# A change to a kernel

A Trainium2 kernel in raw Bass. Each change is traced through the code before it is run; then its result is given, and at the end why.

## The inputs

From the reference program:

~~~python
D_MODEL = 1024
BATCH = 1
SEQ = 512
DEPTH = 1
NSA_HEADS = 16
NSA_KV_GROUPS = 2
NSA_HEADS_PER_GROUP = NSA_HEADS // NSA_KV_GROUPS
NSA_HEAD_DIM = 64
CMP_BLOCK = 32
CMP_STRIDE = 16
CMP_HIDDEN = 256
SLC_BLOCK = 64
SLC_TOPN = 16
WINDOW = 512
Q_BLOCK = 128
ROPE_THETA = 500000.0
ROPE_DIM = NSA_HEAD_DIM // 4
FORCED_SCORE = 1.0e4
RET_HEADS = 8
RET_KEY_DIM = 64
RET_VAL_DIM = 128
RET_CHUNK = 128
RET_ROPE_THETA = 10000.0
D_FF = 2816
EPS = 1e-6
GN_EPS = 1e-5
NEG_INF = -1e30
NSA_Q_W = NSA_HEADS * NSA_HEAD_DIM
NSA_KV_W = NSA_KV_GROUPS * NSA_HEAD_DIM
NSA_GATE_W = 3 * NSA_HEADS
RET_QK_W = RET_HEADS * RET_KEY_DIM
RET_V_W = RET_HEADS * RET_VAL_DIM
IN_WIDTHS = (NSA_Q_W, NSA_KV_W, NSA_KV_W, NSA_KV_W, NSA_KV_W, NSA_KV_W, NSA_KV_W,
             NSA_GATE_W, RET_QK_W, RET_QK_W, RET_V_W, RET_V_W, 2 * D_MODEL)
D_IN = sum(IN_WIDTHS)
CHUNK = 64
D_MIX = D_MODEL
DIFF_HEADS = 4
DIFF_QK_DIM = 64
DIFF_V_DIM = 2 * DIFF_QK_DIM
DIFF_WIDTH = DIFF_HEADS * DIFF_V_DIM
def setup_inputs(seed=0):
    out = dict(first_inputs(seed))
    for name, value in second_inputs(seed + 1).items():
        if name != "x":
            out[name + "_2"] = value
    return out
def setup_inputs(seed=0):
    import zlib
    import numpy as np
    out = dict(_drawn_inputs(seed))
    spreads = {}
    factors = {'ffn1_norm': 5.458,
     'mix_norm': 4.074,
     'cmp_pos_emb': 3.727,
     'ret_gn_gain': 8.0,
     'ffn2_norm': 7.522,
     'final_norm': 2.933,
     'rel_bias_2': 3.162,
     'ada_b_2': 4.879,
     'norm_g_2': 3.673,
     'diff_q_norm_2': 8.0,
     'diff_k_norm_2': 8.0,
     'diff_lambda_2': 5.944,
     'diff_sub_norm_2': 4.576,
     'mla_q_a_norm_2': 8.0,
     'mla_kv_a_norm_2': 8.0,
     'w_uq_2': 3.551,
     'w_uk_2': 3.914,
     'mla_q_norm_2': 8.0,
     'mla_k_norm_2': 8.0}
    for name, (base, spread) in spreads.items():
        noise = np.random.default_rng([zlib.crc32(name.encode()), seed]).standard_normal(out[name].shape)
        drawn = base * np.exp(spread * noise) if base else spread * noise
        out[name] = __import__('jax').numpy.asarray(drawn.astype(out[name].dtype))
    for name, factor in factors.items():
        out[name] = (out[name] * factor).astype(out[name].dtype)
    return out
~~~

## The kernel

This version passes the check below. Parts that the changes do not touch are left out, as marked.

~~~python
from contextlib import ExitStack
import math
import numpy as np
import concourse.bass as bass
from concourse import mybir
F32 = mybir.dt.float32
F32R = mybir.dt.float32r
BF16 = mybir.dt.bfloat16
I32 = mybir.dt.int32
ALU = mybir.AluOpType
ACT = mybir.ActivationFunctionType
AX = mybir.AxisListType.X
P = 128
S = 512
D = 1024
KD = D // P
NT = S // P
# ... lines 18 to 23 left out
HEADS = 16
# ... lines 25 to 27 left out
NCP = 32
# ... lines 29 to 42 left out
C_ID, C_ONE = 0, 128
# ... lines 44 to 50 left out
(G_F1, G_MIX, G_F2, G_FIN, G_N2, G_GN) = (8 * i for i in range(6))
G_DQ, G_DK, G_SUB, G_QA, G_KVA, G_QN, G_QP, G_KN, G_KP, G_LAM = 48, 49, 50, 51, 53, 54, 55, 56, 57, 58
G_C, G_ADAB, G_MOD, G_EPS, G_GNEPS, G_MISC, G_RST = 64, 72, 96, 124, 125, 126, 132
# ... lines 54 to 97 left out
def build(nc, A, out):
    ctx = ExitStack()
    with ctx:
        ctx.enter_context(nc.allow_non_contiguous_dma(reason="short vectors of one number a feature"))
        names = {}
        def sem(name):
            if name not in names:
                names[name] = ctx.enter_context(nc.semaphore(name))
            return names[name]
        base = [16512]
        def at(name, shape, dt, offset=None):
            size = int(np.prod(shape[1:])) * 4
            if offset is None:
                offset = base[0]
                base[0] += (size + 31) // 32 * 32
            assert offset + size <= 229344, (name, offset + size)
            return nc.alloc_sbuf_tensor_at(name, shape, dt, offset=offset)
        cst = at("cst", [P, C_END], F32)
        col = at("col", [P, G_END], F32)
# ... lines 117 to 124 left out
        ARENA = base[0]
        KB = 1024
# ... lines 127 to 130 left out
        ada_sum = at("ada_sum", [P, 3 * D], F32, ARENA + 50 * KB)
        ada_w = [at(f"ada_w{i}", [P, 3 * D // 2], F32, ARENA + 62 * KB + i * 6 * KB) for i in range(3)]
# ... lines 133 to 146 left out
        xin = at("xin", [P, NT, D], F32, ARENA)
        xsq = at("xsq", [P, D], F32, ARENA + 84 * KB)
# ... lines 149 to 238 left out
        diff_out = [diff[:, i, :] for i in range(4)]
        gate_out = [at(f"gate_out{i}", [P, S], F32, ARENA + (60 + 2 * i) * KB) for i in range(2)]
        z_hi = at("z_hi", [P, KD, S], F32R, ARENA + 16 * KB)
# ... lines 242 to 248 stand in the diff
        ones = cst[:, C_ONE:C_ONE + P]
        slabs = []
        first_slab, first_acc = {}, {}
# ... lines 252 to 254 left out
        def stage(name, items, accs):
            first_slab[name] = len(slabs)
# ... lines 257 to 266 left out
        def ffn_slabs(f):
            wg, wu = rows(A[f + "_w_gate"][0]), rows(A[f + "_w_up"][0])
            wd = rows(A[f + "_w_down"][0])
# ... lines 270 to 280 left out
        wi = rows(A["w_in"][0])
# ... lines 282 to 287 left out
        wna, wnr = rows(A["w_branch_nsa"][0]), rows(A["w_branch_ret"][0])
        items = []
        for m in range(KD):
            items.append(([(0, 8, 0, P, wi[:, :, W_GM + m * P:W_GM + (m + 1) * P]),
                           (8, 16, 0, P, wna[:, :, m * P:(m + 1) * P])], 16, P))
            items.append(([(0, 8, 0, P, wi[:, :, W_GM + D + m * P:W_GM + D + (m + 1) * P]),
                           (8, 16, 0, P, wnr[:, :, m * P:(m + 1) * P])], 16, P))
        stage("merge", items, 32)
        stage("wout", [cols_slab(rows(A["w_out"][0]), (c, c + 256)) for c in range(0, D, 256)], 8)
        ffn_slabs("ffn2")
        wa, wz = rows(A["ada_w_2"][0]), rows(A["w_in_2"][0])
        stage("cq", [cols_slab(wz, (Z_CQ, Z_CKV)), cols_slab(wz, (Z_CKV, Z_KR), (Z_KR, Z_G), (Z_KR, Z_G))], 4)
        stage("dqa", [cols_slab(wz, (c, c + 256)) for c in range(Z_DQ, Z_DQ + 768, 256)], 6)
        wuq = A["w_uq_2"][0].rearrange("(k p) (h e) -> p k h e", p=P, h=4)
# ... lines 302 to 304 left out
        stage("ukv", [([(0, 1, 0, 512, rows(A["w_uk_2"][0])), (1, 2, 0, 512, rows(A["w_uv_2"][0]))], 2, 512)], 8)
        stage("dv", [cols_slab(wz, (c, c + 256)) for c in range(Z_DV, Z_CQ, 256)], 8)
        stage("zg", [cols_slab(wz, (Z_G + c, Z_G + c + 256)) for c in (512, 768, 0, 256)], 8)
        wo2 = rows(A["w_out_2"][0])
        stage("wout2", [cols_slab(wo2[:, k:k + 4, :], (c, c + 512), kt=4) for c in (0, 512) for k in (4, 0)], 8)
        stage("end", [], 0)
        names_in_order = list(first_slab)
        spare = (first_slab["zg"] + 1) % 2
# ... lines 313 to 324 left out
        for i, name in enumerate(names_in_order):
            s1 = first_slab[names_in_order[i + 1]] if i + 1 < len(names_in_order) else len(slabs)
            a1 = first_acc[names_in_order[i + 1]] if i + 1 < len(names_in_order) else n_acc[0]
            ns = s1 - first_slab[name]
# ... lines 329 to 334 left out
            _, kt, w = slabs[s]
            return buf[:, 0:kt * w].rearrange("p (k w) -> p k w", k=kt)
        s_raw = [sem(f"w_landed{i}") for i in range(2)]
        s_hi, s_lo, s_used = sem("w_hi_ready"), sem("w_lo_ready"), sem("w_used")
# ... lines 339 to 345 stand in the diff
        VECS = [(g, rows_of(v)) for g, v in (
            (G_F1, A["ffn1_norm"][0]), (G_MIX, A["mix_norm"][0]), (G_F2, A["ffn2_norm"][0]), (G_FIN, A["final_norm"]),
            (G_N2, A["norm_g_2"][0]), (G_C, A["c_2"][0]), (G_ADAB, A["ada_b_2"][0]), (G_QA, A["mla_q_a_norm_2"][0]),
            (G_KVA, A["mla_kv_a_norm_2"][0]), (G_SUB, A["diff_sub_norm_2"][0]),
            (G_QN, A["mla_q_norm_2"][0, 0:128]), (G_KN, A["mla_k_norm_2"][0, 0:128]))]
        VECS += [(G_GN, A["ret_gn_gain"][0]), (G_LAM + 4, rows_of(A["mla_q_a_norm_2"][0]))]
        HALF_VECS = [(G_DQ, row_of(A["diff_q_norm_2"][0])), (G_DK, row_of(A["diff_k_norm_2"][0])),
                     (G_QP, row_of(A["mla_q_norm_2"][0, 128:192])), (G_KP, row_of(A["mla_k_norm_2"][0, 128:192])),
                     (G_LAM, A["diff_lambda_2"][0])]
# ... lines 355 to 376 left out
        def _(sp):
            def load(dst, src, name):
                sp.dma_start(dst, src).then_inc(sem(name), 16)
            def load_x(half):
                q = slice(half * D // 2, (half + 1) * D // 2)
                for t in range(NT):
                    load(xin[:, t, q], A["x"][0, t * P:(t + 1) * P, q], f"xin_landed{half}")
            count = {}
            early, late = {}, {}
            for i in range(10):
                src = qT[:, i, :] if i < 8 else kv_s[:, i - 8, :]
                tile = i if i < 8 else i + 2
                (late if tile % 2 else early).setdefault(first_slab["qk"] + tile // 2, []).append((src, 8, first_acc["qk"] + tile + 1))
            for i in range(8):
                (late if i % 2 else early).setdefault(first_slab["rqk"] + i // 2, []).append(((rq, rk)[i // 4][:, i % 4, :], 32, first_acc["rqk"] + i + 1))
            late[first_slab["cq"] + 1] = [(ckr[:, 1, :], 32, first_acc["cq"] + 4)]
            late[first_slab["uq"]] = [(qm[:, j, :], 32, first_acc["uq"] + j + 1) for j in (4, 5)]
            def swap_halves(src, half, evacuated):
                r = count.get("swaps", 0)
                count["swaps"] = r + 1
                sp.wait_ge(acc_free, evacuated)
                if r in swap_used:
                    sp.wait_ge(sem("rope_done"), swap_used[r])
                for b in (0, 64):
                    for o in (0, half):
                        sp.dma_start(swap_buf(r)[b + o:b + o + half, :], src[b + half - o:b + 2 * half - o, :]).then_inc(sem(f"swap_landed{r % 2}"), 16)
            load(cst[:, 0:2 * P], A["consts"][:, 0:2 * P], "ident_landed")
            load_x(0)
            for s, (parts, kt, w) in enumerate(slabs):
# ... lines 406 to 409 left out
                if s == 2:
                    for g, v in VECS[1:]:
                        load(vrow[g:g + v.shape[0], :], v, "vec_landed")
                    for g, v in HALF_VECS:
                        for r0 in (0, 64):
                            load(vrow[g:g + v.shape[0], r0:r0 + 64], v, "vec_landed")
                    load(cst[:, 2 * P:], A["consts"][:, 2 * P:], "const_landed")
                if s >= 2:
                    sp.wait_ge(s_hi, s - 1)
                    sp.wait_ge(s_lo, s - 1)
                v = slab_view(w_raw[s % 2], s)
                for k0, k1, c0, c1, src in parts:
                    dst = v[:, k0:k1, c0:c1]
                    if len(src.shape) == 3 and src.shape[1] == 4 and k1 - k0 == 1:
                        dst = v[:, k0, c0:c1].rearrange("p (h e) -> p h e", h=4)
                    sp.dma_start(dst, src).then_inc(s_raw[s % 2], 16)
                for tile in early.get(s - 3, []):
                    swap_halves(*tile)
                if 3 <= s < 19:
                    i = s - 3
                    if i >= 3:
                        sp.wait_ge(sem("ada_used"), i - 2)
                    load(ada_w[i % 3][:, :], wa[:, i // 2, 1536 * (i % 2):1536 * (i % 2) + 1536], f"ada_landed{i % 3}")
                if s == first_slab["qk"] + 1:
                    sp.wait_ge(acc_full, first_acc["qk"])
                    load(pos_tok[:, :], A["cmp_pos_emb"][0].rearrange("(c j) d -> c (j d)", j=2), "pos_tok_landed")
                    load(w1[:, :, :], A["cmp_k_w1"][0].rearrange("(c p) n -> p c n", p=P), "cmp_landed")
                    for i, n2 in enumerate(("cmp_k_w2", "cmp_v_w2")):
                        for dup in range(2):
                            load(w2[:, i, :, 64 * dup:64 * dup + 64], A[n2][0].rearrange("(c p) n -> p c n", p=P), "cmp_landed")
                if s == first_slab["qk"] + 3:
                    sp.wait_ge(sem("rs_ready"), 2)
                    c0 = 0
                    for buf in w1v:
                        n = buf.shape[1]
                        load(buf[:, :, :], A["cmp_v_w1"][0].rearrange("(c p) n -> p c n", p=P)[:, c0:c0 + n, :], "cmp_landed")
                        c0 += n
                if s == first_slab["zg"] + 1:
                    for i in range(2):
                        sp.wait_ge(sem(f"bias_stored{i}"), 128)
                    for h in range(4):
                        for t in range(NT):
                            if h:
                                sp.wait_ge(sem("nm_ready"), 80 + 4 * h - 3 + t)
# ... lines 454 to 459 stand in the diff
                            sp.wait_ge(sem("o_free"), 8)
                        else:
                            sp.wait_ge(sem("r_m"), 8 * (pair - 1))
                        for h in (2 * pair, 2 * pair + 1):
                            load(dec[h % 4], A["decay"][h], f"dec_landed{h % 4}")
                if s == first_slab["ffn2_up0"] + 2:
                    sp.wait_ge(acc_full, first_acc["ffn2_up0"])
                    load(posi[:, :], A["positions_2"][0:1, :].broadcast_to([P, S]), "pos_landed")
                    load(poci[:, :], A["positions_2"][0].rearrange("(t p) -> p t", p=P), "pos_landed")
                    load(rbt[:, :], A["rel_bias_2"], "pos_landed")
            for i in range(2 * NT):
                cols, t = slice(i // NT * 512, i // NT * 512 + 512), i % NT
                sp.wait_ge(sem("osb_ready"), i + 1)
                sp.dma_start(out[0, t * P:(t + 1) * P, cols], osb[:, t, cols]).then_inc(sem("out_stored"), 16)
            sp.wait_ge(sem("out_stored"), 32 * NT)
        @block.gpsimd
        def _(pool):
            def weigh(u):
# ... lines 478 to 481 left out
                pool.tensor_scalar(p_, p_, mstat[:, u % 2, 6:7], gates[:, t, g0:g0 + 1], ALU.mult, ALU.mult).then_inc(sem("p_ready"), 1)
# ... lines 483 to 491 left out
        def tick(ins, name):
            ins.then_inc(sem(name), 1)
            count[name] = count.get(name, 0) + 1
            return count[name]
        UNITS2 = [(kind, h, t) for kind in (1, 0) for h in range(4) for t in range(NT)]
# ... lines 497 to 505 left out
        def _(act):
# ... lines 507 to 517 left out
            def each_slab(name, tile_work, per_slab, first=0):
                a = first_acc[name]
                i = names_in_order.index(name)
                n = first_slab[names_in_order[i + 1]] - first_slab[name]
# ... lines 522 to 527 left out
            def square(n, k):
                act.wait_ge(acc_free, first_acc[(None, "ffn1_down1", "wout", "ffn2_down1")[n]] + k + 1)
# ... lines 530 to 538 left out
            def high(n, k):
                act.wait_ge(acc_free, first_acc[("xT", "ffn1_down1", "wout")[n]] + k + 1)
# ... lines 541 to 552 left out
            def deviation(n):
# ... lines 554 to 556 left out
                act.activation((std, std, std_w, rsf)[n][:, :], bank[5][:, :], ACT.Sqrt, bias=col[:, G_EPS:G_EPS + 1], scale=1.0 / D).then_inc(sem("nstd"), 1)
            def big_norm(n):
# ... lines 559 to 563 left out
                else:
                    act.wait_ge(sem("gmm"), 1)
                    act.activation(std[:, :], bank[4][:, :], ACT.Sqrt, bias=col[:, G_EPS2:G_EPS2 + 1], scale=1.0 / D).then_inc(sem("token_std"), 1)
# ... lines 567 to 573 left out
            def norm_square(src):
# ... lines 575 to 577 left out
                tick(act.activation(nsq[q % 4][:, :], src, ACT.Square), "ssq")
            def norm_sqrt(sums, batch, parts, scale):
# ... lines 580 to 583 left out
                tick(ins, "sstd")
# ... lines 585 to 601 left out
            act.activation(xstat[:, 1, :], xstat[:, 0, :], ACT.Sqrt, bias=col[:, G_EPS:G_EPS + 1], scale=1.0 / D).then_inc(sem("nstd"), 1)
# ... lines 603 to 645 left out
            def vg(i, a):
                act.wait_ge(sem("rst_ready"), 1)
# ... lines 648 to 650 left out
            def exps(u, b, n, maps, scale):
                act.wait_ge(sem("nm_ready"), attended(u))
# ... lines 653 to 804 left out
            def diff_values(i, a):
                if i == 0:
                    norm_sqrt(22, 1, slice(0, P), col[:, G_ADAB:G_ADAB + 1])
                    act.wait_ge(sem("rst_ready"), 2)
# ... lines 809 to 834 left out
            for v in range(len(UNITS2)):
# ... lines 836 to 840 left out
                if v in (0, 2):
                    act.wait_ge(acc_full, first_acc["zg"])
# ... lines 843 to 848 left out
                norm_square(diff_out[h])
            def zg(i, a):
                if i == 0:
                    norm_sqrt(26, 2, slice(0, P), 1.0 / 128)
# ... lines 853 to 859 stand in the diff
            each_slab("wout2", nothing, 2)
        @block.tensor
        def _(pe):
            slab_at, acc_at = [0], [0]
# ... lines 864 to 912 left out
            def big_norm(n):
                if n == 3:
                    pe.wait_ge(sem("sqg_added"), 6)
                    pe.matmul(bank[4][:, :], ones, sqgsum[:, :], start=True, stop=False)
                    pe.wait_ge(sem("nsqg"), KD)
                    pe.matmul(bank[4][:, :], ones, sqg[(KD - 1) % 2][:, :], start=False, stop=True).then_inc(sem("gmm"), 1)
# ... lines 919 to 921 left out
                pe.matmul(bank[5][:, :], ones, (sqsum_w if n == 2 else sqsum)[:, :], start=True, stop=True).then_inc(sem("nmm"), 1)
            def norm_sum(weights, quarter, start, stop, again=False):
# ... lines 924 to 927 left out
                if not again:
                    tick(ins, "smm")
            def widen(batch, quarter, row, n=1):
# ... lines 931 to 937 left out
                if n == 1:
                    c = 32 * (quarter % 2) + row
                    tick(pe.matmul(wide_bank(j)[:, :], pick[:, c:c + 1].to_broadcast([P, P]), rs_rows[quarter // 2][:, :], start=True, stop=True), "wide_full")
                    return
                for i in range(2):
                    c = 32 * quarter + row + i
                    ins = pe.matmul(wide_bank(j)[64 * i:64 * i + 64, :], ident[r, c:c + 1].to_broadcast([32, 64]), rs[r, :], start=True, stop=True)
                tick(ins, "wide_full")
            pe.wait_ge(sem("ident_landed"), 16)
            pe.wait_ge(sem("f1_landed"), 16)
            pe.transpose(bank[6][:, 0:KD], vrow[G_F1:G_F1 + KD, :], ident[0:KD, 0:KD]).then_inc(sem("cols_full"), 1)
            for k in range(KD):
# ... lines 950 to 954 left out
                for t in range(NT):
                    ins = pe.transpose(o[:, t * P:(t + 1) * P], xin[:, t, k * P:(k + 1) * P], ident)
# ... lines 957 to 978 left out
            def token_std():
                pe.wait_ge(sem("x_inv"), 1)
                pe.wait_ge(sem("x_out"), 4)
                for t in range(NT):
                    ins = pe.matmul(bank[5][:, t * P:(t + 1) * P], xstat[:, 2, t:t + 1].to_broadcast([P, P]), ident, start=t == 0, stop=t == NT - 1)
                ins.then_inc(sem("nmm"), 1)
            def ffn(f, n):
                for half in range(2):
                    for m in range(HALF_F):
# ... lines 988 to 991 left out
                        if f == "ffn2" and half == 0 and m == 3:
                            pe.wait_ge(sem("lam_prod"), 1)
                            pe.matmul(bank[7][:, 0:2], ones, lamt[:, 0:2], start=True, stop=True).then_inc(sem("lam_sum"), 1)
# ... lines 995 to 997 left out
                            pe.matmul(bank[4][:, 4:8], ident[0:32, 31:32].to_broadcast([32, P]), rbt[:, :], start=True, stop=True).then_inc(sem("dcol_full"), 1)
# ... lines 999 to 1003 left out
                        if f == "ffn1" and half == 0 and m == 1:
                            token_std()
                            pe.wait_ge(sem("vec_landed"), 16 * N_VEC_DMAS)
                            pe.transpose(bank[7][:, 0:N_VEC], vrow[:, :], ident[0:N_VEC, 0:N_VEC]).then_inc(sem("cols_full"), 1)
# ... lines 1008 to 1015 stand in the diff
                        hid0 = (0 if f == "ffn1" else KF) + half * HALF_F
                        feature_tile(wh, wl, 0, HALF_F, slice(0, P), (u_hi, u_lo), ready=("hid_ready", hid0) if m == 0 else None)
            ffn("ffn1", 0)
            pe.wait_ge(sem("const_landed"), 16)
            for i in range(6):
# ... lines 1021 to 1025 left out
                for j in range(2):
                    feature_tile(wh, wl, 0, KD, slice(j * P, (j + 1) * P), (h_hi, h_lo))
                    m = 2 * i + j - 1
                    if m == 1:
                        pe.wait_ge(sem("rs_ready"), 2)
# ... lines 1031 to 1036 stand in the diff
                        pe.transpose(bank[6][:, 0:16], pos_tok[:, :], ident[0:16, 0:16]).then_inc(sem("posT_full"), 1)
            a0 = acc_at[0]
            for half in range(2):
                wh, wl = use_slab()
# ... lines 1041 to 1056 left out
            def turn_hidden():
                pe.wait_ge(sem("hid_cmp_ready"), 1)
                for c in range(2):
                    ins = pe.transpose(bank[7][:, 256 + c * P:256 + c * P + P], hid[:, c * P:(c + 1) * P], ident)
# ... lines 1061 to 1087 left out
            def turn(u, blocks, maps):
# ... lines 1089 to 1091 left out
                for i in range(maps):
                    if i:
                        pe.wait_ge(sem("p1_ready"), attended(u))
                    for b in range(blocks):
                        ins = pe.transpose(bank[4 + i][:, b * P:(b + 1) * P], Pm[u % 2][:, i, b * P:(b + 1) * P], ident)
                ins.then_inc(sem("pt_full"), 1)
            def turn1(u):
# ... lines 1099 to 1104 left out
                for j in range(4):
                    ins = pe.transpose(bank[4][:, j * P:(j + 1) * P], sc[t % 2][:, 4 * j:4 * j + 4, :], ident)
# ... lines 1107 to 1259 left out
            def beside():
# ... lines 1261 to 1281 left out
                if slot == 21:
# ... lines 1283 to 1288 left out
                    for t in range(NT):
                        ins = pe.matmul(bank[4][:, t:t + 1], rsx[0:1, t * P:(t + 1) * P], ones[0:1, 0:1], start=True, stop=True)
# ... lines 1291 to 1337 left out
            def scores2(v):
                kind, h, t = UNITS2[v]
                u, q = U0 + v, slice(UNITS2[v][2] * P, UNITS2[v][2] * P + P)
                pe.wait_ge(sem("p_exp"), u - 1)
                if v == 0:
                    pe.wait_ge(acc_free, first_acc["zg"] - 3)
                if t == 0 and kind:
# ... lines 1345 to 1348 left out
                if kind == 0:
# ... lines 1350 to 1359 left out
            def values2(v):
                kind, h, t = UNITS2[v]
# ... lines 1362 to 1366 left out
                for b in range(NT):
                    ins = pe.matmul(o, (dv, vm)[kind][:, b, h * P:(h + 1) * P], PTm[u % 2][:, 0, b * P:(b + 1) * P], start=b == 0, stop=b == NT - 1)
# ... lines 1369 to 1376 left out
            pe.wait_ge(acc_free, first_acc["zg"])
# ... lines 1378 to 1386 left out
            values2(len(UNITS2) - 1)
            pe.wait_ge(sem("pt_evac"), U0 + len(UNITS2))
            def token_rows(b):
                if b >= 2:
# ... lines 1391 to 1401 stand in the diff
                    wh, wl = use_slab()
                feature_tile(wh, wl, 0, KD, slice(i % 2 * P, i % 2 * P + P), (h_hi, h_lo))
                if i == 0:
                    pe.wait_ge(sem("o_free"), 16)
# ... lines 1406 to 1413 left out
                for b in range(2 * i, min(2 * i + 2, N_ROWS)):
# ... lines 1415 to 1434 left out
        def _(dve):
            def done(ins, name="dve_seq"):
                dve.wait_ge(sem(name), tick(ins, name))
# ... lines 1438 to 1463 left out
            def copy_tile(dst, n=S):
                free(dve.tensor_copy(dst, take()[:, 0:n]))
            def scale_tile(dst, n=S):
                free(dve.tensor_mul(dst, take()[:, 0:n], rsx[:, 0:n]))
            def scale_rows(dst, t, n):
                free(dve.tensor_scalar(dst, take()[:, 0:n], col[:, G_RST + t:G_RST + t + 1], None, ALU.mult))
            def low(n, k):
                g = (G_F1, G_MIX, G_F2)[n] + k
                dve.wait_ge(sem("h_hi_ready"), n * KD + k + 1)
                tick(dve.scalar_tensor_tensor(h_lo[:, k, :], x[:, k, :], col[:, g:g + 1], h_hi[:, k, :], ALU.mult, ALU.subtract), "h_ready")
            def add_square(n, k):
                s_, t_ = (sq_w, sqsum_w) if n == 2 else (sq, sqsum)
                dve.wait_ge(sem("dve_seq"), count.get("dve_seq", 0))
# ... lines 1477 to 1493 left out
            def final_tile(k):
                done(dve.scalar_tensor_tensor(x[:, k, :], x[:, k, :], col[:, G_FIN + k:G_FIN + k + 1], rsf[:, :], ALU.mult, ALU.mult))
# ... lines 1496 to 1498 left out
            def final_norm():
                def low3(k):
                    dve.wait_ge(sem("h_hi_ready"), 3 * KD + k + 1)
                    tick(dve.tensor_sub(h_lo[:, k, :], hn[k % 4][:, :], h_hi[:, k, :]), "h_ready")
                dve.wait_ge(sem("token_std"), 1)
                for k in range(KD):
# ... lines 1505 to 1507 left out
                    tick(dve.scalar_tensor_tensor(hn[k % 4][:, :], std[:, :], col[:, G_MOD + k:G_MOD + k + 1], xg[:, k, :], ALU.mult, ALU.add), "hn_ready")
# ... lines 1509 to 1512 left out
                for h in (slice(0, 64), slice(64, P)):
                    done(dve.tensor_copy(pick[h, :], ident[h, h]))
# ... lines 1515 to 1517 left out
            def rope(src, cos, sin, dsts):
# ... lines 1519 to 1523 left out
                for i, (dst, q) in enumerate(dsts):
                    ins = dve.tensor_add(dst, tmp[q[0]:q[1], :], other[q[0]:q[1]])
# ... lines 1526 to 1539 left out
            def scaled(dst, src, g, name="dve_seq"):
                j = count.get("wide_used", 0)
                dve.wait_ge(sem("wide_full"), j + 1)
                done(dve.scalar_tensor_tensor(dst, src, col[:, g:g + 1], wide_bank(j)[:, :], ALU.mult, ALU.mult), "wide_used")
# ... lines 1544 to 1550 left out
            tick(dve.tensor_copy(col[:, G_F1:G_F1 + KD], bank[6][:, 0:KD]), "cols_ready")
# ... lines 1552 to 1559 left out
            for k in range(4, KD):
                dve.wait_ge(sem("h_hi_ready"), k + 1)
                tick(dve.scalar_tensor_tensor(h_lo[:, k, :], bank[k][:, :], col[:, G_F1 + k:G_F1 + k + 1], h_hi[:, k, :], ALU.mult, ALU.subtract), "h_ready")
# ... lines 1563 to 1572 left out
            def modulate(i):
                half = ada_sum[:, 1536 * (i % 2):1536 * (i % 2) + 1536]
# ... lines 1575 to 1577 left out
                if i >= 2:
                    dve.wait_ge(sem("ada_used"), i - 1)
                    tick(dve.scalar_tensor_tensor(half, ada_w[i % 3][:, :], sc_f[:, i // 2:i // 2 + 1], half, ALU.mult, ALU.add), "ada_used")
                else:
                    tick(dve.tensor_scalar(half, ada_w[i % 3][:, :], sc_f[:, 0:1], None, ALU.mult), "ada_used")
            def prepare(m):
                if m == 0:
                    done(dve.memset(lamt[:, :], 0.0))
                    done(dve.memset(col[:, G_ADAB:G_ADAB + 1], 1.0 / 192))
                    for q in range(4):
                        done(dve.memset(col[32 * q:32 * q + 4, G_ADAB:G_ADAB + 1], 1.0 / 64))
# ... lines 1589 to 1591 left out
                if m == 1:
# ... lines 1593 to 1596 left out
                    done(dve.tensor_scalar(lim, lim, 64.0, None, ALU.add))
                if m == 2:
                    a0, a1, a2, a3 = (z[:, :] for z in ang)
                    done(dve.tensor_scalar(a0, posb, cst[:, C_MISC + 1:C_MISC + 2], None, ALU.mult))
                    done(dve.tensor_scalar(a1, a0, 1.0 / (2 * math.pi), None, ALU.mult))
                    done(dve.tensor_scalar(a1, a1, 12582912.0, None, ALU.add))
                    done(dve.tensor_scalar(a1, a1, 12582912.0, None, ALU.subtract))
                    for part in TURN:
                        done(dve.scalar_tensor_tensor(a0, a1, -part, a0, ALU.mult, ALU.add))
                    done(dve.tensor_scalar(a1, a0, math.pi / 2, None, ALU.add))
                    done(dve.tensor_scalar(a2, a1, math.pi, -2 * math.pi, ALU.is_gt, ALU.mult))
# ... lines 1608 to 1611 left out
                if m == 3:
                    for q in range(4):
                        r = slice(32 * q, 32 * q + 32)
                        done(dve.tensor_scalar(thr[r, :], posb[r, q:S:4], cst[r, C_MISC:C_MISC + 1], None, ALU.add))
                if m == 4:
                    dve.wait_ge(sem("dcol_full"), 1)
                    done(dve.tensor_copy(dcol[:, :], bank[4][:, 0:4]))
                    done(dve.tensor_scalar(dsig[:, :], bank[4][:, 0:4], 0.5, None, ALU.mult))
                    for q in range(4):
                        r = slice(32 * q, 32 * q + 1)
                        done(dve.scalar_tensor_tensor(dsig[r, :], bank[4][r, 4:8], 0.5, dsig[r, :], ALU.mult, ALU.add))
                    done(dve.memset(wf[:, :], 0.0))
                    done(dve.memset(wsig[:, :], 0.0))
                    done(dve.tensor_scalar(tsig[:, :], thr[:, :], -1.0, 0.5, ALU.mult, ALU.add))
# ... lines 1626 to 1635 left out
                if m == 6:
                    done(dve.tensor_mul(col[:, G_ROOT:G_ROOT + KD], col[:, G_FIN:G_FIN + KD], col[:, G_FIN:G_FIN + KD]))
                    done(dve.tensor_scalar(col[:, G_ROOT:G_ROOT + KD], col[:, G_ROOT:G_ROOT + KD], EPS, None, ALU.add), "root_in")
                    done(dve.tensor_mul(col[:, G_OUT:G_OUT + KD], col[:, G_FIN:G_FIN + KD], col[:, G_MOD + 8:G_MOD + 16]), "gain_out")
                    done(dve.memset(col[:, G_EPS2:G_EPS2 + 1], EPS * EPS), "gain_out")
                if m == 5:
# ... lines 1642 to 1644 left out
                    done(dve.tensor_scalar(col[:, G_SUB:G_SUB + 1], col[:, G_SUB:G_SUB + 1], 1.0 - LAM_INIT, None, ALU.mult))
            step_at = [8]
            def steps(i):
# ... lines 1648 to 1650 left out
                tick(dve.tensor_scalar(step_of(i)[:, :], posb, thr[:, b:b + 1], None, ALU.is_ge), "step_ready")
# ... lines 1652 to 1656 left out
            def ffn(f, n):
                for half in range(2):
                    for m in range(HALF_F):
# ... lines 1660 to 1668 left out
                        weights_low()
                        if f == "ffn2" and half == 0:
                            prepare(m)
                        if f == "ffn1" and half == 0:
# ... lines 1673 to 1680 stand in the diff
                            tile_done(n, m)
                        if f == "ffn2" and half and 1 <= m < 5:
                            steps(4 * m - 4)
                            steps(4 * m - 2)
# ... lines 1685 to 1699 left out
            for j in range(12):
                scale_tile((qT[:, j, :] if j < 8 else (kv_c, kv_s)[(j - 8) // 2][:, j % 2, :]))
                freed()
                if j % 2:
                    weights_low()
# ... lines 1705 to 1710 stand in the diff
                    dve.wait_ge(sem("posT_full"), 1)
                    for g in range(GROUPS):
                        for odd in range(2):
                            done(dve.tensor_copy(posT[64 * g:64 * g + 64, odd, :], bank[6][64 * odd:64 * odd + 64, 0:16]))
                if j >= 8 and j < 10:
                    i = j - 8
                    for g in range(GROUPS):
                        for odd in range(2):
                            q = slice(64 * g, 64 * g + 64)
                            tokens = kv_c[q, i, :].rearrange("p (n c two) -> p two c n", c=8, two=2)[:, odd, :, :]
                            for late in range(2):
                                blocks = T3[64 * odd:64 * odd + 64, i, 8 * late:8 * late + 8, NCP * g:NCP * g + NCMP]
                                place = posT[q, odd, 8 * late:8 * late + 8].unsqueeze(2).to_broadcast([64, 8, NCMP])
                                tick(dve.tensor_add(blocks, tokens[:, :, late:late + NCMP], place), "T3_ready")
                    if i:
                        tick(dve.memset(T3[:, :, :, NCMP:NROW:NCP], 0.0), "T3_ready")
# ... lines 1727 to 1738 left out
            def gelu_in():
# ... lines 1740 to 1742 left out
                done(dve.tensor_scalar(gl[0][:, :], gl[0][:, :], 0.044715, 1.0, ALU.mult, ALU.add))
                done(dve.tensor_mul(gl[0][:, :], gl[0][:, :], hid[:, :]), "gelu_in")
            def gelu_out():
                dve.wait_ge(sem("gelu_tanh"), 1)
                done(dve.scalar_tensor_tensor(hid[:, :], gl[1][:, :], 1.0, hid[:, :], ALU.add, ALU.mult), "hid_cmp_ready")
            def hidden_rows():
                dve.wait_ge(sem("hidT_full"), 1)
                for i in range(2):
                    turned = bank[7][:, 256:512].rearrange("p (c i g n) -> p c i g n", c=2, i=2, g=2)[:, :, i, :, 0:NCMP]
                    done(dve.tensor_scalar(hidT[:, :, i, :, 0:NCMP], turned, 0.5, None, ALU.mult), "dve_seq" if i else "hidT_ready")
# ... lines 1753 to 1771 left out
            def cmp_peaks(u, t):
                n = 8 * t + 8
                s_ = sc[t % 2][:, :, 0:n]
                add = cst[:, C_CADD + t * NCP:C_CADD + t * NCP + n].unsqueeze(1).to_broadcast([P, HEADS, n])
# ... lines 1776 to 1778 left out
                done(dve.tensor_add(s_, bank[2 * (u % 2)][:, :].rearrange("p (h n) -> p h n", h=HEADS)[:, :, 0:n], add))
# ... lines 1780 to 1793 left out
            def neg_scores(u, i, n, add, scale):
                s_ = score_bank(u)[i][:, 0:n]
                return dve.tensor_tensor_reduce(s_, s_, add, -scale, 3.0e38, ALU.add, ALU.min, mstat[:, u % 2, 2 + i:3 + i])
            def peaks(u):
# ... lines 1798 to 1809 left out
                tick(neg_scores(u, 1, n, mask[:, S - n:S], SCALE), "nm_ready")
            def sums(u, maps):
                dve.wait_ge(sem("p_exp"), u + 1)
                tick(dve.reciprocal(mstat[:, u % 2, 6:6 + maps], mstat[:, u % 2, 4:4 + maps]), "sum_ready")
# ... lines 1814 to 1818 left out
            def weigh_second(u):
# ... lines 1820 to 1823 left out
                tick(dve.tensor_scalar(p_, p_, mstat[:, u % 2, 7:8], gates[:, t, g1:g1 + 1], ALU.mult, ALU.mult), "p1_ready")
# ... lines 1825 to 1967 left out
            def low_part(h, i):
# ... lines 1969 to 1978 left out
                tick(ins, "head_split")
            def evacuate(dst, t=None):
# ... lines 1981 to 1986 left out
                elif slot < 10 or slot in (16, 17):
                    scale_tile(dst)
                else:
                    copy_tile(dst)
# ... lines 1991 to 2008 left out
                if slot == 21:
                    dve.wait_ge(sem("rst_full"), 2)
                    done(dve.tensor_copy(col[:, G_RST:G_RST + NT], bank[4][:, 0:NT]), "rst_ready")
                if slot == 26:
                    inverse(3)
                if slot == 27:
                    dve.wait_ge(sem("sign_ready"), 64)
                    for t in range(NT):
                        done(dve.tensor_scalar(hidden[t], posb, lim[:, t:t + 1], NEG, ALU.is_ge, ALU.mult), "hidden_ready" if t == 3 else "dve_seq")
# ... lines 2018 to 2047 left out
            def peaks2(v):
                kind, h, t = UNITS2[v]
                u = U0 + v
                if kind == 0:
                    dve.wait_ge(sem("bias_ready"), v - 15)
                add = hidden[t] if kind else bias[:, t, :]
                dve.wait_ge(sem("s_full"), u + 1)
                ins = neg_scores(u, 0, S, add, (SCALE, MLA_SCALE)[kind])
                if UNITS2[v - 1][0] == 0 and v >= 16:
                    lam_sums(v - 1)
                if kind == 0:
                    ins = neg_scores(u, 1, S, add, SCALE)
                tick(ins, "nm_ready")
            def lam_sums(v):
# ... lines 2062 to 2064 left out
                tick(dve.tensor_scalar(mstat[:, u % 2, 7:8], mstat[:, u % 2, 7:8], neglam, None, ALU.mult), "sum_ready")
            def weigh2(v):
                kind = UNITS2[v][0]
                u = U0 + v
                p0 = Pm[u % 2][:, 0, :]
                if kind == 0:
                    dve.wait_ge(sem("map1_ready"), v - 15)
                    tick(dve.scalar_tensor_tensor(p0, p0, mstat[:, u % 2, 6:7], Pm[u % 2][:, 1, :], ALU.mult, ALU.add), "p_ready")
# ... lines 2073 to 2075 left out
                tick(dve.tensor_scalar(p0, p0, mstat[:, u % 2, 6:7], None, ALU.mult), "p_ready")
# ... lines 2077 to 2094 left out
            for i, m in enumerate(Z_ORDER):
# ... lines 2096 to 2098 left out
                    scale_tile(gate_out[(i + 1) % 2][:, :])
                dve.wait_ge(sem("zg_ready"), i + 1)
                if i:
                    dve.wait_ge(sem("z_ready"), i)
# ... lines 2103 to 2111 stand in the diff
            for i in range(2 * NT):
                cols, t = slice(i // NT * 512, i // NT * 512 + 512), i % NT
# ... lines 2114 to 2119 stand in the diff
                if i in (1, 3):
                    weights_low()
PI32 = 3.1415925
TURN = [6.28125, 0.0019340515136718750, 2 * math.pi - 6.28125 - 0.0019340515136718750]
IN_NAMES = ["x", "ffn1_norm", "ffn1_w_gate", "ffn1_w_up", "ffn1_w_down", "mix_norm", "w_in", "cmp_pos_emb",
            "cmp_k_w1", "cmp_k_w2", "cmp_v_w1", "cmp_v_w2", "ret_gn_gain", "w_branch_nsa", "w_branch_ret", "w_out",
            "ffn2_norm", "ffn2_w_gate", "ffn2_w_up", "ffn2_w_down", "final_norm", "c_2", "positions_2", "rel_bias_2",
            "ada_w_2", "ada_b_2", "norm_g_2", "w_in_2", "diff_q_norm_2", "diff_k_norm_2", "diff_lambda_2",
            "diff_sub_norm_2", "mla_q_a_norm_2", "mla_kv_a_norm_2", "w_uq_2", "w_uk_2", "w_uv_2", "mla_q_norm_2",
            "mla_k_norm_2", "w_out_2"]
def kernel(**inputs):
# ... lines 2131 to 2135 left out
    aps = {n: nc.dram_tensor(f"in_{n}", a.shape, mybir.dt.from_np(a.dtype), kind="ExternalInput").ap() for n, a in arrays.items()}
    out = nc.dram_tensor("out", [1, S, D], F32, kind="ExternalOutput").ap()
# ... lines 2138 to 2140 left out
~~~

## The check

Each version is built for the chip and then run in the instruction-level simulator with its race detector on. The run must end, and the outputs must be finite and agree with the reference within bounds. A version can fail by a data race, a semaphore race, a deadlock, NaN or inf, wrong values, a read of memory that it has not written, or a refusal by the build. The simulator fills memory that was never written with NaN and refuses most reads of bytes that still belong to an earlier tile.

## Change 1, to the kernel above

~~~diff
--- before.py
+++ after.py
@@ -242,7 +242,10 @@
         z_lo = at("z_lo", [P, KD, S], F32R, ARENA + 32 * KB)
         osb = at("osb", [P, NT, D], F32, ARENA)
         gate_row = at("gate_row", [P, D], F32, ARENA + 48 * KB)
-        gate_diag = at("gate_diag", [P, KD, P], F32, ARENA + 52 * KB)
+        mod_rows = [at(f"mod_rows{i}", [P, S], F32, ARENA + (62 + 2 * i) * KB) for i in range(2)]
+        gate_b = at("gate_b", [P, S], F32, ARENA + 66 * KB)
+        mod_turn = at("mod_turn", [16, P], F32, ARENA + 78 * KB)
+        mod_dram = nc.dram_tensor("mod_scratch", [3 * D], F32, kind="Internal").ap()
         bias_dram = nc.dram_tensor("bias_scratch", [4, S, S], F32, kind="Internal").ap()
         bank = [ctx.enter_context(nc.psum_tensor(f"bank{i}", [P, S], F32)) for i in range(8)]
         ident = cst[:, C_ID:C_ID + P]
@@ -339,7 +342,7 @@
         acc_full, acc_free = sem("acc_full"), sem("acc_free")
         block = ctx.enter_context(nc.Block())
         Z_ORDER = [4, 5, 6, 7, 0, 1, 2, 3]
-        N_ROWS = 2 + 2 * NT
+        N_ROWS = 2 * NT
         row_bank = lambda b: bank[6 + b % 2]
         rows_of = lambda v: v.rearrange("(k p) -> k p", p=P)
         row_of = lambda v: v.rearrange("(k p) -> k p", k=1)
@@ -454,6 +457,21 @@
                             else:
                                 sp.wait_ge(sem("s_full"), U0 + 8)
                             load(bias[:, t, :], bias_dram[h, t * P:(t + 1) * P, :], f"bias_landed{t}")
+                if s == first_slab["ffn1_up1"] + 3:
+                    sp.wait_ge(sem("ada_used"), 16)
+                    for i in range(2):
+                        load(gate_b[32 * i:32 * i + 1, :], A["ada_b_2"][0:1, 2 * D + S * i:2 * D + S * i + S], "gate_b_landed")
+                if s == first_slab["ffn1_down1"] + 4:
+                    sp.wait_ge(sem("mod_rows_ready"), 3)
+                    for j in range(6):
+                        q = 32 * (j % 4)
+                        load(mod_dram[j * S:(j + 1) * S].rearrange("(o n) -> o n", o=1), mod_rows[j // 4][q:q + 1, :], "mod_stored")
+                if s == first_slab["ffn1_down1"] + 6:
+                    sp.wait_ge(sem("mod_stored"), 16 * 6)
+                    load(mod_turn[:, :], mod_dram[0:2 * D].rearrange("(k p) -> k p", p=P), "mod_landed")
+                if s == first_slab["zg"] + 2:
+                    sp.wait_ge(sem("nm_ready"), 84)
+                    load(gate_row[:, :], mod_dram[2 * D:3 * D].rearrange("(o n) -> o n", o=1).broadcast_to([P, D]), "gate_landed")
                 for pair, at_slab in enumerate((first_slab["rv"], first_slab["rv"], first_slab["rg"], first_slab["rg"] + 1)):
                     if s == at_slab:
                         if pair < 2:
@@ -853,7 +871,7 @@
                 act.wait_ge(acc_free, a + 1)
                 act.activation(gate_out[i % 2][:, :], gate_out[i % 2][:, :], ACT.Silu).then_inc(sem("zg_ready"), 1)
                 for b in range(2 * i, min(2 * i + 2, N_ROWS)):
-                    dst = osb[:, b // 2, b % 2 * 512:b % 2 * 512 + 512] if b < 2 * NT else gate_row[:, 512 * (b - 2 * NT):512 * (b - 2 * NT) + 512]
+                    dst = osb[:, b // 2, b % 2 * 512:b % 2 * 512 + 512]
                     act.wait_ge(sem("row_full"), b + 1)
                     act.activation(dst, row_bank(b)[:, :], ACT.Copy).then_inc(sem("row_out"), 1)
             each_slab("zg", zg, 2)
@@ -1008,8 +1026,9 @@
                         feature_tile(wh, wl, KD, KD, slice(0, P), (h_hi, h_lo))
                     if f == "ffn1" and half:
                         pe.wait_ge(sem("ada_used"), 16)
-                        for j in range(24):
-                            ins = pe.matmul(bank[7][:, j:j + 1], ada_sum[:, j * P:(j + 1) * P], ones[:, 0:1], start=True, stop=True)
+                        for j in range(6):
+                            q = 32 * (j % 4)
+                            ins = pe.matmul(bank[7 - j // 4][q:q + 32, :], ones[:, 0:32], ada_sum[:, j * S:(j + 1) * S], start=True, stop=True)
                         ins.then_inc(sem("ada_full"), 1)
                     for m in range(KD):
                         wh, wl = use_slab()
@@ -1031,6 +1050,10 @@
                         for t in range(NT):
                             ins = pe.matmul(bank[6][:, t:t + 1], rsx[0:1, t * P:(t + 1) * P], ones[0:1, 0:1], start=True, stop=True)
                         ins.then_inc(sem("rst_full"), 1)
+                    if m == 3:
+                        pe.wait_ge(sem("mod_landed"), 16)
+                        pe.wait_ge(sem("rst_ready"), 1)
+                        pe.transpose(bank[6][:, 32:48], mod_turn[:, :], ident[0:16, 0:16]).then_inc(sem("mod_full"), 1)
                     if m == 5:
                         pe.wait_ge(sem("pos_tok_landed"), 16)
                         pe.wait_ge(sem("rst_ready"), 1)
@@ -1391,11 +1414,7 @@
                     pe.wait_ge(sem("row_out"), b - 1)
                 for m in range(4):
                     o = row_bank(b)[:, m * P:(m + 1) * P]
-                    if b < 2 * NT:
-                        ins = pe.transpose(o, x[:, 4 * (b % 2) + m, b // 2 * P:(b // 2 + 1) * P], ident)
-                    else:
-                        pe.wait_ge(sem("diag_ready"), 4 * (b - 2 * NT) + m + 1)
-                        ins = pe.matmul(o, ones, gate_diag[:, 4 * (b - 2 * NT) + m, :], start=m == 0, stop=m == 3)
+                    ins = pe.transpose(o, x[:, 4 * (b % 2) + m, b // 2 * P:(b // 2 + 1) * P], ident)
                 ins.then_inc(sem("row_full"), 1)
             for i in range(KD):
                 if i % 2 == 0:
@@ -1673,8 +1692,10 @@
                             modulate(m)
                     if f == "ffn1" and half:
                         dve.wait_ge(sem("ada_full"), 1)
-                        done(dve.tensor_add(col[:, G_MOD:G_MOD + 24], bank[7][:, 0:24], col[:, G_ADAB:G_ADAB + 24]))
-                        done(dve.scalar_tensor_tensor(col[:, G_MOD + 8:G_MOD + 16], col[:, G_MOD + 8:G_MOD + 16], 1.0, col[:, G_N2:G_N2 + 8], ALU.add, ALU.mult), "mod_ready")
+                        dve.wait_ge(sem("gate_b_landed"), 32)
+                        tick(dve.tensor_copy(mod_rows[0][:, :], bank[7][:, :]), "mod_rows_ready")
+                        for q in (0, 32):
+                            tick(dve.tensor_add(mod_rows[1][q:q + 1, :], bank[6][q:q + 1, :], gate_b[q:q + 1, :]), "mod_rows_ready")
                     for m in range(KD):
                         free(dve.scalar_tensor_tensor(x[:, m, :], take()[:, :], 0.5, x[:, m, :], ALU.mult, ALU.add))
                         if half:
@@ -1705,6 +1726,10 @@
                 if j == 1:
                     dve.wait_ge(sem("rst_full"), 1)
                     done(dve.tensor_copy(col[:, G_RST:G_RST + NT], bank[6][:, 0:NT]), "rst_ready")
+                if j == 5:
+                    dve.wait_ge(sem("mod_full"), 1)
+                    done(dve.tensor_add(col[:, G_MOD:G_MOD + 16], bank[6][:, 32:48], col[:, G_ADAB:G_ADAB + 16]))
+                    done(dve.scalar_tensor_tensor(col[:, G_MOD + 8:G_MOD + 16], col[:, G_MOD + 8:G_MOD + 16], 1.0, col[:, G_N2:G_N2 + 8], ALU.add, ALU.mult), "mod_ready")
                 if 1 <= j <= 8:
                     rope(qT[:, j - 1, :], cosN, sinN, [(qT[:, j - 1, :], (0, P))])
                 if j == 7:
@@ -2103,9 +2128,6 @@
                 done(dve.tensor_mul(tmp[:, :], (diff_out + latent_out)[m], gate_out[i % 2][:, :]))
                 done(dve.tensor_copy(z_hi[:, m, :], tmp[:, :]))
                 done(dve.tensor_sub(z_lo[:, m, :], tmp[:, :], z_hi[:, m, :]), "z_ready")
-                if i < 4:
-                    for k in (2 * i, 2 * i + 1):
-                        tick(dve.tensor_scalar(gate_diag[:, k, :], ident, col[:, G_MOD + 16 + k:G_MOD + 17 + k], None, ALU.mult), "diag_ready")
                 if i % 2:
                     weights_low()
             freed()
@@ -2114,6 +2136,7 @@
                 o = (tmp, tmp2)[i % 2][:, :]
                 if i == 0:
                     dve.wait_ge(sem("row_out"), N_ROWS)
+                    dve.wait_ge(sem("gate_landed"), 16)
                 free(dve.tensor_mul(o, take()[:, :], gate_row[:, cols]))
                 freed()
                 done(dve.tensor_add(osb[:, t, cols], osb[:, t, cols], o), "osb_ready")
~~~

### Trace

1. The diff, hunk by hunk.
 - Buffers: `gate_diag` goes. New are `mod_rows[0..1]` (62 and 64 KB), `gate_b` (66 KB), `mod_turn` (78 KB, 16 partitions) and DRAM `mod_scratch` of 3072 numbers.
 - `N_ROWS` goes from 10 to 8.
 - SP: four loads or stores, at `ffn1_up1`+3, `ffn1_down1`+4, `ffn1_down1`+6 and `zg`+2.
 - ACT: rows no longer go to `gate_row`.
 - PE, ffn1 half 1: six 512-wide matmuls into banks 7 and 6 replace 24 one-column ones.
 - PE, qk, `m == 3`: a transpose into `bank[6][:, 32:48]`.
 - PE `token_rows`: transposes only.
 - DVE, ffn1 half 1: banks 7 and 6 to `mod_rows`. DVE, qk, `j == 5`: `col` from bank 6. DVE, zg: diag writes go. DVE, wout2: a wait on `gate_landed`.

2. The six matmuls. For j=0..3, q is 0, 32, 64, 96 in bank 7; for j=4, 5, q is 0 and 32 in bank 6. `ones[:, 0:32]` gives 32 output rows over 512 columns, one bank each. The Trainium skill's PSUM page says a `first_mm` clear covers the bank by the written quadrants, so `start=True` in one quadrant leaves the others alone. `tensor_copy(mod_rows[0], bank[7])` reads 128 written partitions; the adds read rows 0 and 32 of bank 6, both written. PE waits `ada_used` 16 and DVE waits `ada_full`. Operands are legal and filled.

3. Does the SP wait on `ada_used` 16 at `ffn1_up1`+3 hang? With half of ffn1 being 11 up slabs and 8 down slabs, that is s=22. The ada loads run at s=3..18, and i=15 (s=18) already waits `ada_used` 13, so in the passing code at least 13 modulations must finish before slab 19 is even issued. `modulate(m)` is printed for half 0's up tiles; the other calls are in left-out lines. The load lag of three slabs fits one modulation a slab, ending in down0. Nothing printed puts the last three after slab 22, so no cycle is shown.

4. Reuse of 62 to 80 KB. `ada_w[0]` is 62 to 68, and `ada_w[2]` is 74 to 80. Its last readers are modulate 15 and 14. `gate_b` is loaded after `ada_used` 16; `mod_rows` is written by DVE after those reads on its own in-order queue and behind `ada_full`; `mod_turn` is loaded later still. Other tenants of these bytes, apart from `gate_out[1]`, stand in left-out lines and cannot be judged.

5. The path through DRAM. `mod_rows_ready` counts 1 + 2 = 3, and SP waits for 3 at down1+4. By then slab 34 needed `s_lo` 33, work DVE does beyond the start of down1, so no hang shows. Six stores add 96 to `mod_stored`, and SP waits `16 * 6` before reading `mod_dram[0:2D]` as 16 by 128. Row j*512 of DRAM holds chunk j, and [k, p] is k*128+p, which transposes to column k. That matches the old column layout. The full-count wait before the dependent DMA is what the skill's DMA page asks for.

6. The gate row. Columns 2048..3071 are chunks 4 and 5, with the bias added from `gate_b` rows 0 and 32. Each is stored once, then broadcast to `gate_row`, with `mod_stored` already waited on. At zg+1 the bias loop's last wait is 80+12-3+3 = 92, so the wait on 84 at zg+2 is already met. DVE waits `gate_landed` 16 before the multiply. The bytes at 48 to 52 KB are now filled earlier than before; whoever held them is in left-out lines.

7. Rows. `N_ROWS` 8 gives b pairs for i=0..3, and ACT ticks `row_out` eight times. DVE waits for 8. The removed `diag_ready` had its waiter removed with it. Counts agree.

8. Bank 6 in qk, PE side. `m = 2 * i + j - 1` is handled after tile m+1. `m == 1` writes columns 0:4 and ticks `rst_full`. `m == 3`, after tile 4, waits `mod_landed` and `rst_ready` 1, so DVE's read of 0:4 is over, then writes 32:48 and ticks `mod_full`. `m == 5`, after tile 6, waits `pos_tok_landed` 16 and `rst_ready` 1, then transposes `pos_tok` into `bank[6][:, 0:16]`.

9. Bank 6, DVE side. At j=5, after `scale_tile`, `freed()` and `weights_low()`, DVE waits `mod_full` and runs `dve.tensor_add(col[:, G_MOD:G_MOD + 16], bank[6][:, 32:48], ...)`, then ticks `mod_ready`. Can PE's `m == 5` write come while this read is still open? `rst_ready` 1 was ticked at j=1, four tiles earlier, so it says nothing of j=5. `pos_tok_landed` comes from a load at slab qk+1 that waits only `acc_full`.

10. Does PE reach `m == 5` only after j=5's read by another route? Tile 6 needs an accumulator: the latest release that could matter is tile 5's, done inside `scale_tile` ahead of the read. It needs slab qk+3's low part; any `weights_low()` at j=5 also stands ahead of the read. `mod_ready` is not waited on in the `m == 5` branch. Semaphore increments that gate PE thus all precede the `tensor_add` in DVE order, and nothing printed puts the read before the transpose.

11. Are the columns enough to keep them apart? 0:16 and 32:48 share no bytes, but both lie in one 2 KiB bank and all four quadrants. The skill's PSUM page says a TensorE write and a VectorE read of the same bank and quadrant collide even at disjoint columns, and that the guard belongs on the bank. In time, tile 6's matmuls stand between, so an actual overlap needs DVE to lag by more than a tile; the missing order does not depend on that.

12. After that, j=7 reads `posT` behind `posT_full`, and `done` closes j=5's chain into `mod_ready` itself; `G_ADAB` is overwritten only by `prepare(0)` in ffn2, later.

13. Weighing. Values, counts and DRAM ordering close. The unordered pair on bank 6, PE's `pos_tok` transpose against DVE's modulation read, is the one fault the printed lines show. The forecast is a PSUM bank conflict; the doubt is whether it is reported for disjoint columns that seldom overlap in time.

Verdict before the run: it fails with a data race (chance of passing: 40 in 100).

### Result

The version failed with a data race.

~~~text
PsumBankConflict: PSUM bank conflict (core 0): DVE READ(bank6) and the earlier PE WRITE(bank6) both use PSUM bank 6, partitions 0-31, and nothing orders them: the earlier instruction is PE instruction #1803 and engine DVE is only synchronized with PE instructions through #1778.
Prior Instruction I-5106 :  PE Matmult wait:S[rst_ready]>=1 out=[dt.float32@bank6_set:[[512, 128], [1, 16]]] in=[dt.float32@cst_49_set:[[3208, 16], [1, 16]], dt.float32@pos_tok_111_set:[[128, 16], [1, 128]]] start_tensor_calc=True stop_tensor_calc=True is_transpose=True tile_size=(32, 128) tile_position=(0, 0)  update:S[posT_full]++1
Current Instruction I-13148 : DVE TensorTensor wait:S[mod_full]>=1 out=[dt.float32@col_50_set+96:[[136, 128], [1, 16]]] in=[dt.float32@bank6_set+32:[[512, 128], [1, 16]], dt.float32@col_50_set+72:[[136, 128], [1, 16]]] op=AluOpType.add  update:S[dve_seq]++1
~~~

## Trying a fix

Steps 9 and 10 found it: I-5106, PE #1803, is the `pos_tok` transpose waiting only `rst_ready` 1; I-13148 is the `j == 5` add on bank 6. DVE is synchronized with PE through #1778. The transpose must wait for `mod_ready`, which follows that read.

~~~diff
--- before.py
+++ after.py
@@ -1057,4 +1057,5 @@
                     if m == 5:
                         pe.wait_ge(sem("pos_tok_landed"), 16)
+                        pe.wait_ge(sem("mod_ready"), 1)
                         pe.wait_ge(sem("rst_ready"), 1)
                         pe.transpose(bank[6][:, 0:16], pos_tok[:, :], ident[0:16, 0:16]).then_inc(sem("posT_full"), 1)
~~~

`mod_ready` is ticked after the bank 6 read has completed, so the transpose follows it. No printed cycle arises: DVE at `j == 5` needs tile 5 and `mod_full`, both issued by PE before `m == 5`, and `posT` is needed only at `j == 7`. The remaining risk is a left-out tenant of the new buffers, of `gate_row` filled earlier, or a left-out wait that makes `j == 5` depend on a later tile. A pass is likelier than not. Chance of passing: 77 in 100.

The patched version passed the check.

The run confirms the order on bank 6 and shows no second fault; the patched version was not run on a chip. The patch cures the fault by adding the missing order. The wait also covers the `scalar_tensor_tensor` after the read, which does not touch bank 6; a wait on an increment of the `tensor_add` alone would order the bank as well. The cause's "waiting only `rst_ready` 1" leaves out `pos_tok_landed` 16. "`posT` is needed only at `j == 7`" is false: it is written there and read at `j` 8 and 9.

## Why change 1 failed

Before the change, the `j == 1` copy was the last printed read of bank 6 before the `pos_tok` write, and its tick protected the bank. The rule, from the message and the Trainium skill's page on PSUM, goes by bank and quadrant, not by address. On a chip an overlap in time raises `PSUM_COLLISION` and can give wrong data, by that page; whether these two would overlap is not run.

The trace in hindsight. The forecast was right, and by the real cause: steps 9 to 11 decided it and hold. One slip does not touch the verdict: step 12 says that `j == 7` reads `posT`, where the code copies bank 6 into `posT` behind `posT_full`. The result settles the doubt left in step 13: the checker reports disjoint columns of one bank, and asks for an order rather than an overlap in time. Step 3 rested partly on `modulate` calls in left-out lines, and steps 4 and 6 left other tenants of the arena to unseen lines; the patched version keeps those lines unchanged and passed the check, which settles them for the simulator only.

To carry over. When a new PSUM read is placed in a bank that already has a later writer, check that a wait, or a chain of waits and queue order, puts the writer after the new read and not only after the older one, counting by bank and quadrant even where the columns differ.
